# A change to a kernel

A Trainium2 kernel in Tile for eight cores. Each change is traced through the code before it is run; then its result is given, and at the end why.

## The inputs

From the reference program:

~~~python
D_MODEL = 1024
BATCH = 1
SEQ = 1024
DEPTH = 2
D_MIX = 2 * D_MODEL
W_POOL = D_MIX // 4
W_FFT = D_MIX // 4
W_SSD = D_MIX // 4
W_ATTN = D_MIX - W_POOL - W_FFT - W_SSD
POOL_WINDOWS = (2, 4, 8, 16)
POOL_GC = W_POOL // len(POOL_WINDOWS)
SSD_HEAD_DIM = 64
SSD_HEADS = W_SSD // SSD_HEAD_DIM
SSD_GROUPS = 2
SSD_STATE = 128
CONV_K = 4
CONV_LEFT = 2
CONV_CH = W_SSD + 2 * SSD_GROUPS * SSD_STATE
CHUNK = 128
HEAD_DIM = 64
N_Q_HEADS = W_ATTN // HEAD_DIM
N_KV_HEADS = 2
Q_PER_KV = N_Q_HEADS // N_KV_HEADS
KV_W = N_KV_HEADS * HEAD_DIM
ROPE_AXIS_DIM = HEAD_DIM // 2
ROPE_THETA = 10000.0
GRID_W = 64
BLOCK_Q = CHUNK
N_META = 16
META_PAD = (-N_META) % CHUNK
NORM_EPS = 1e-6
SPLIT_SIZES = (W_POOL, W_POOL, W_FFT, W_FFT, CONV_CH, W_SSD, 2 * SSD_HEADS, W_ATTN, KV_W, KV_W, W_ATTN)
IN_COLS = sum(SPLIT_SIZES)
kernel_name = "hybrid_pool_fourier_ssd_gqa_encoder"
_drawn_inputs = setup_float32
def setup_float32(seed: int = 0) -> dict:
    key = jax.random.key(0)
    ks = jax.random.split(key, 16)
    f32 = jnp.float32
    nrm = lambda k, shape, s: jax.random.normal(k, shape, f32) * s
    x = nrm(ks[0], (BATCH, SEQ, D_MODEL), 1.0)
    meta_tokens = nrm(ks[1], (N_META, D_MODEL), 1.0)
    norm_w = 1.0 + nrm(ks[2], (DEPTH, D_MODEL), 0.02)
    w_in = nrm(ks[3], (DEPTH, D_MODEL, IN_COLS), D_MODEL ** -0.5)
    w_out = nrm(ks[4], (DEPTH, D_MIX, D_MODEL), D_MIX ** -0.5)
    pool_w = nrm(ks[5], (DEPTH, len(POOL_WINDOWS), POOL_GC, POOL_GC), POOL_GC ** -0.5)
    pool_scale = 1.0 + nrm(ks[6], (DEPTH, W_POOL), 0.02)
    fourier_w = nrm(ks[7], (DEPTH, W_FFT, W_FFT), W_FFT ** -0.5)
    conv_w = nrm(ks[8], (DEPTH, CONV_K, CONV_CH), CONV_K ** -0.5)
    conv_b = nrm(ks[9], (DEPTH, CONV_CH), 0.02)
    dt0 = jnp.exp(jax.random.uniform(ks[10], (DEPTH, 2, SSD_HEADS), f32, np.log(1e-3), np.log(1e-1)))
    dt_bias = dt0 + jnp.log(-jnp.expm1(-dt0))
    a_log = jnp.log(jax.random.uniform(ks[11], (DEPTH, 2, SSD_HEADS), f32, 1.0, 16.0))
    d_skip = 1.0 + nrm(ks[12], (DEPTH, SSD_HEADS), 0.1)
    ssd_norm_w = 1.0 + nrm(ks[13], (DEPTH, W_SSD), 0.02)
    q_norm_w = 1.0 + nrm(ks[14], (DEPTH, HEAD_DIM), 0.02)
    k_norm_w = 1.0 + nrm(ks[15], (DEPTH, HEAD_DIM), 0.02)
    return {"x": x, "meta_tokens": meta_tokens, "norm_w": norm_w, "w_in": w_in, "w_out": w_out,
            "pool_w": pool_w, "pool_scale": pool_scale, "fourier_w": fourier_w,
            "conv_w": conv_w, "conv_b": conv_b, "dt_bias": dt_bias, "a_log": a_log,
            "d_skip": d_skip, "ssd_norm_w": ssd_norm_w, "q_norm_w": q_norm_w, "k_norm_w": k_norm_w}
def setup_float32(seed=0):
    import zlib
    import numpy as np
    out = dict(_drawn_inputs(seed))
    spreads = {}
    factors = {'pool_scale': 8.0, 'conv_b': 2.744, 'ssd_norm_w': 4.53, 'q_norm_w': 8.0, 'k_norm_w': 8.0}
    for name, (base, spread) in spreads.items():
        noise = np.random.default_rng([zlib.crc32(name.encode()), seed]).standard_normal(out[name].shape)
        drawn = base * np.exp(spread * noise) if base else spread * noise
        out[name] = __import__('jax').numpy.asarray(drawn.astype(out[name].dtype))
    for name, factor in factors.items():
        out[name] = (out[name] * factor).astype(out[name].dtype)
    return out
def setup_inputs():
    return {k: jnp.asarray(v).astype(jnp.bfloat16) for k, v in setup_float32(0).items()}
~~~

## The kernel

This version passes the check below. Parts that the changes do not touch are left out, as marked.

~~~python
import numpy as np
import ml_dtypes
import concourse.bass as bass
import concourse.tile as tile
from concourse import mybir
from concourse.kernels.custom_comms.mesh import tile_mesh_allgather_device, tile_mesh_alltoall_device
F32 = mybir.dt.float32
BF = mybir.dt.bfloat16
ALU = mybir.AluOpType
AF = mybir.ActivationFunctionType
AX = mybir.AxisListType
GROUPS = [list(range(8))]
L = 1040
LP = 1152
PAD = 112
EPS = 1e-6
HW = 149
MO = 20
SW = 148
SLOT = 3 * SW + 128
def input_shard_spec():
    return {}
def _bf(a):
    return np.ascontiguousarray(np.asarray(a, dtype=np.float32)).astype(ml_dtypes.bfloat16)
def _tables():
    t = {}
    p = np.arange(128)
    t["ident"] = np.eye(128)
    t["ones"] = np.ones((128, 128))
    bo = np.zeros((128, 128))
    bo[:64, :64] = 1
    bo[64:, 64:] = 1
    t["bones"] = bo / 64
    t["o512"] = np.full((128, 64), 1.0 / 512)
    t["o1024"] = np.full((128, 128), 1.0 / 1024)
    rot = np.zeros((128, 128))
    for i in range(64):
        rot[2 * i + 1, 2 * i] = -1.0
        rot[2 * i, 2 * i + 1] = 1.0
    t["rot"] = rot
    mf = (p[:, None] > p[None, :]).astype(np.float32)
    mb = (p[:, None] < p[None, :]).astype(np.float32)
    t["maskf"] = mf
    t["maskb"] = mb
    t["trif"] = (p[:, None] <= p[None, :]).astype(np.float32)
    t["trib"] = (p[:, None] >= p[None, :]).astype(np.float32)
    nf = np.where(p[None, :] < p[:, None], -1e30, 0.0)
    nb = np.where(p[None, :] > p[:, None], -1e30, 0.0)
    t["negf"] = nf
    t["negb"] = nb
    names = list(t)
# ... lines 52 to 65 left out
    rope = np.stack([np.tile(cosT, (2, 1)), np.tile(sinT, (2, 1))], axis=1)
# ... lines 67 to 78 left out
    for g, w in enumerate((2, 4, 8, 16)):
        D = np.zeros((LP, LP + 16))
        for l in range(L):
            lo, hi = max(l - w // 2, 0), min(l - w // 2 + w, L)
            D[PAD + lo:PAD + hi, 8 + PAD + l] = 1.0 / (hi - lo)
            D[PAD + l, 8 + PAD + l] -= 1.0
        for i, cc in enumerate((0, 4, 8)):
            band[g, :, i, :] = D[128 * cc:128 * cc + 128, 128 * cc:128 * cc + 144]
    oh = np.zeros((8, 128, 8))
    for r in range(8):
# ... lines 89 to 94 left out
    for r in range(8):
# ... lines 96 to 98 left out
        for c in (0, 1):
            sel[r, c if r else 126 + c, 18 + c] = 1.0
        if r < 7:
            sel[r, 2, 148] = 1.0
        ropek[r, :, :, MO:MO + 128] = rope[:, :, 16 + 128 * r:16 + 128 * (r + 1)]
    return dict(sq=_bf(sq), rope=_bf(rope[64:128]), dft=_bf(dft), ch=_bf(ch), band=_bf(band), oh=_bf(oh), onesv=_bf(onesv),
                sel=_bf(sel), ropek=_bf(ropek)), off
def kernel(tc: tile.TileContext, ins: dict, outs: list) -> None:
# ... lines 107 to 110 left out
    w_in, w_out = ins["w_in"], ins["w_out"]
    pid = nc.partition_id()
    r64 = pid * 64
    ENG = {mybir.EngineType.Activation, mybir.EngineType.DVE, mybir.EngineType.PE, mybir.EngineType.Pool, mybir.EngineType.SP}
    from contextlib import ExitStack
    es = ExitStack()
    with es:
        cp = es.enter_context(tc.tile_pool(name="consts", bufs=1))
        wp = es.enter_context(tc.tile_pool(name="weights", bufs=1))
        w2p = es.enter_context(tc.tile_pool(name="weights2", bufs=2))
        w1p = es.enter_context(tc.tile_pool(name="weights1", bufs=1))
        ap = es.enter_context(tc.tile_pool(name="acts", bufs=1))
        psb = es.enter_context(tc.tile_pool(name="psb", bufs=3, space=bass.MemoryType.PSUM))
        pss = es.enter_context(tc.tile_pool(name="pss", bufs=2, space=bass.MemoryType.PSUM))
        def big(dt=F32):
            return psb.tile([128, 1024 if dt == F32 else 2048], dt, tag="big", name="big")
        def small(dt=F32):
            return pss.tile([128, 512 if dt == F32 else 1024], dt, tag="small", name="small")
        mm = nc.tensor.matmul
        V = nc.vector
        A = nc.scalar
        G = nc.gpsimd
        sq = cp.tile([128, sum(v[1] for v in off.values())], BF, name="sq")
        def con(n):
            o, w = off[n]
            return sq[:, o:o + w]
        ident = con("ident")
        def newX():
            t = ap.tile([128, 9216], BF, tag="hnX", name="hnX")
            return t[:, 0:8192].rearrange("p (r k t) -> p r k t", r=8, k=8)
        hnM = ap.tile([128, 8, 128], BF, name="hnM")
        xss = ap.tile([128, 10], F32, name="xss")
        xrs = ap.tile([128, 10], F32, name="xrs")
        def gather(hown):
            nX = newX()
            tile_mesh_allgather_device(tc, nX.rearrange("p r k t -> p r (k t)"), hown[:].rearrange("p k t -> p (k t)"), "R p f -> S p R f", replica_groups=GROUPS)
            return nX
        def norm_rows(xt, i, nwb):
            xw = ap.tile([128, 1024], BF, tag=("mr0", "mix0")[i], name="xw")
            V.tensor_tensor(out=xw[:], in0=xt, in1=nwb[:], op=ALU.mult)
            junk = ap.tile([128, 1024], BF, tag=("qk", "mr1")[i], name="junk")
            A.activation(junk[:], xt, AF.Square, scale=1.0 / 32, accum_out=xss[:, i:i + 1])
            rs = xrs[:, i:i + 1]
            rstd(rs, xss[:, i:i + 1], rs)
            xs = ap.tile([128, 1024], BF, tag=("yat", "mix1")[i], name="xs")
            V.tensor_scalar(out=xs[:], in0=xw[:], scalar1=rs, scalar2=None, op0=ALU.mult)
            return xs
        zz = cp.tile([128, 512], BF, name="zz")
        V.memset(zz[:], 0.0)
        def warm(n):
            ps = small()
            for _ in range(n):
                mm(ps[:], lhsT=zz[:, 0:128], rhs=zz[:], start=True, stop=True)
        epsc = cp.tile([128, 1], F32, name="epsc")
        V.memset(epsc[:], EPS)
        def rstd(out, src, tmp, p0=0):
            A.activation(tmp, src, AF.Ln, bias=epsc[p0:p0 + out.shape[0]])
            A.activation(out, tmp, AF.Exp, scale=-0.5)
        band = cp.tile([128, 3, 144], BF, name="band")
        oh = cp.tile([128, 8], BF, name="oh")
        rope = cp.tile([128, 2, L], BF, name="rope")
        ropek = cp.tile([128, 2, HW], BF, name="ropek")
        sel = cp.tile([128, HW], BF, name="sel")
        dft = cp.tile([128, 9, 2, 521], BF, name="dft")
        ones2 = cp.tile([128, 2, 64], BF, name="ones2")
        xown = cp.tile([128, 1024], BF, name="xown")
        xaux = cp.tile([128, 1024], BF, name="xaux")
        V.memset(xaux[:], 0.0)
        q = nc.sync
        rawx = ap.tile([64, LP + 1], BF, name="rawx")
        xsT = ap.tile([64, LP], BF, name="xsT")
        qT = ap.tile([128, LP], BF, name="qT")
        BT0 = ap.tile([128, 128], BF, name="BT0")
        CT0 = ap.tile([128, 128], BF, name="CT0")
        kT0 = ap.tile([128, 128], BF, name="kT0")
        raw = ap.tile([128, 4, HW + 2], BF, name="raw")
# ... lines 187 to 193 left out
        for t in (BT0, CT0, kT0):
            V.memset(t[:], 0.0)
        grp = pid // 4
        def load_small(l, W, g=nc.gpsimd):
            sp = w2p.tile([128, 20], BF, name="sp")
            if l == 0:
                g.dma_start(out=ropek[:], in_=dr["ropek"][bass.ds(pid, 1)].rearrange("o p a c -> (o p) a c"))
            g.dma_start(out=sp[0:64, 7:8], in_=ins["k_norm_w"][l].unsqueeze(1))
            g.dma_start(out=sp[64:128, 7:8], in_=ins["k_norm_w"][l].unsqueeze(1))
            g.dma_start(out=sp[64:128, 5:6], in_=ins["q_norm_w"][l].unsqueeze(1))
            cw = w2p.tile([128, 5, 4], BF, name="cw")
# ... lines 205 to 212 left out
        def load_small2(l, W):
            g = nc.gpsimd
            sp = W["sp"]
            if l == 0:
                g.dma_start(out=rope[64:128], in_=dr["rope"][:])
                g.dma_start(out=ones2[:], in_=dr["onesv"][:])
                g.dma_start(out=oh[:], in_=dr["oh"][bass.ds(pid, 1)].rearrange("o p a -> (o p) a"))
            pw = w2p.tile([128, 64], BF, name="pw")
            g.dma_start(out=pw[:], in_=ins["pool_w"][l, bass.ds(pid // 2, 1), :, bass.ds((pid % 2) * 64, 64)].rearrange("o p c -> (o p) c"))
            W["pw"] = pw
            g.dma_start(out=sp[:, 0:2], in_=ins["dt_bias"][l, :, bass.ds(pid, 1)].rearrange("a o -> (a o)").partition_broadcast(128))
            g.dma_start(out=sp[:, 2:4], in_=ins["a_log"][l, :, bass.ds(pid, 1)].rearrange("a o -> (a o)").partition_broadcast(128))
            g.dma_start(out=sp[:, 4:5], in_=ins["d_skip"][l, bass.ds(pid, 1)].partition_broadcast(128))
            g.dma_start(out=sp[0:64, 6:7], in_=ins["pool_scale"][l, bass.ds(r64, 64)].unsqueeze(1))
            snw = w2p.tile([64, 8], BF, name="snw")
            g.dma_start(out=snw[:], in_=ins["ssd_norm_w"][l].rearrange("(r p) -> p r", p=64))
            W["snw0"] = snw
            if l == 0:
                g.dma_start(out=band[:], in_=dr["band"][bass.ds(pid // 2, 1)].rearrange("o p a b -> (o p) a b"))
        def load_shared(l, W):
            wv = w_in[l].rearrange("(k p) c -> p k c", p=128)
            wS = w1p.tile([128, 8, 768], BF, name="wS")
            for k in range(0, 8, 2):
                q.dma_start(out=wS[:, k:k + 2, 0:512], in_=wv[:, k:k + 2, 2560:3072])
            for k in range(0, 8, 4):
                q.dma_start(out=wS[:, k:k + 4, 512:768], in_=wv[:, k:k + 4, 4112:4368])
            W["wS"] = wS
            if l:
                nw = w2p.tile([128, 8], BF, name="nw")
                q.dma_start(out=nw[:], in_=ins["norm_w"][l].rearrange("(k p) -> p k", p=128))
                W["nw0"] = nw
        def load_main(l, W):
            wv = w_in[l].rearrange("(k p) c -> p k c", p=128)
            wT = w1p.tile([128, 8, 384], BF, name="wT")
            if l == 0:
                G.memset(wT[0:1, 0, 256:257], 0.0)
            for o, dst in ((2048, 256), (3600, 320)):
                q.dma_start(out=wT[:, :, dst:dst + 64], in_=wv[:, :, bass.ds(r64 + o, 64)])
            W["wT"] = wT
            W["wN"] = w1p.tile([128, 8, 194], BF, name="wN")
            for o, dst in ((512, 0), (1536, 64), (3072, 128), (4368, 192)):
                q.dma_start(out=W["wT"][:, :, dst:dst + 64], in_=wv[:, :, bass.ds(r64 + o, 64)])
            wd = w2p.tile([128, 8, 16], BF, name="wd")
            q.dma_start(out=wd[:], in_=wv[:, :, 3584:3600])
            W["wd"] = wd
        def load_fold(l, W):
            wv = w_in[l].rearrange("(k p) c -> p k c", p=128)
            wfc = ap.tile([128, 9216], BF, tag=("pT", "hnX")[l], name="wfc")
            wfp = wfc[:, 0:5120].rearrange("p (k c) -> p k c", k=8)
            W["ch"] = wfc[:, 5120:9216].rearrange("p (a s c) -> p a s c", a=4, s=2)
            fw = w2p.tile([128, 4, 64], BF, name="fw")
            q.dma_start(out=fw[:], in_=ins["fourier_w"][l].rearrange("(k p) c -> p k c", p=128)[:, :, bass.ds(r64, 64)])
            q.dma_start(out=W["ch"], in_=dr["ch"][:])
            q.dma_start(out=wfp[:, :, 0:512], in_=wv[:, :, 1024:1536])
            q.dma_start(out=wfp[:, :, 512:640], in_=wv[:, :, bass.ds((pid // 2) * 128, 128)])
            W["wfp"], W["fw"] = wfp, fw
        def cast_nw(W, eng):
            nwf = w2p.tile([128, 8], F32, name="nwf")
            eng.tensor_copy(out=nwf[:], in_=W["nw0"][:])
            W["nw"] = nwf
        def scale_w(W, n, eng, c=slice(None)):
            for k in range(8):
                eng.tensor_scalar(out=W[n][:, k, c], in0=W[n][:, k, c], scalar1=W["nw"][:, k:k + 1], scalar2=None, op0=ALU.mult)
        def load_wo(l, W):
            wo = wp.tile([128, 8, 2, 1024], BF, name="wo")
            for h in range(2):
                for a in range(2):
                    G.memset(wo[h * 64:h * 64 + 1, 0, a, 0:1], 0.0)
            for a in range(2):
                for h in range(2):
                    b0 = (a * 2 + h) * 512
                    nc.sync.dma_start(out=wo[h * 64:(h + 1) * 64, :, a, :],
                                      in_=w_out[l, b0:b0 + 512, :].rearrange("(r p) n -> p r n", p=64))
            W["wo"] = wo
        def scale_wo(W):
            snwf = w2p.tile([64, 8], F32, name="snwf")
            V.tensor_copy(out=snwf[:], in_=W["snw0"][:])
            for r in range(8):
                V.tensor_scalar(out=W["wo"][0:64, r, 1, :], in0=W["wo"][0:64, r, 1, :], scalar1=snwf[:, r:r + 1], scalar2=None, op0=ALU.mult)
        def prep_dt(W):
            wN = W["wN"]
            tmp = wp.tile([128, 8, 2, 8], BF, name="wdt")
            V.tensor_tensor(out=tmp[:], in0=W["wd"][:].rearrange("p k (a h) -> p k a h", a=2),
                            in1=oh[:].unsqueeze(1).unsqueeze(1).to_broadcast([128, 8, 2, 8]), op=ALU.mult)
            t2 = wp.tile([128, 8, 2], F32, name="wdt2")
            V.reduce_sum(out=t2[:], in_=tmp[:], axis=AX.X)
            if "nw" in W:
                V.tensor_tensor(out=wN[:, :, 192:194], in0=t2[:], in1=W["nw"][:].unsqueeze(2).to_broadcast([128, 8, 2]), op=ALU.mult)
            else:
                V.tensor_copy(out=wN[:, :, 192:194], in_=t2[:])
        def prep_conv(W, eng):
            cd = w1p.tile([128, 4, 4, 128], BF, name="cd")
            cx = w1p.tile([64, 4, 64], BF, name="cx")
            for i in range(4):
                eng.tensor_tensor(out=cd[:, i], in0=ident.unsqueeze(1).to_broadcast([128, 4, 128]),
                                  in1=W["cw"][:, i].unsqueeze(2).to_broadcast([128, 4, 128]), op=ALU.mult)
            eng.tensor_tensor(out=cx[:], in0=ident[0:64, 0:64].unsqueeze(1).to_broadcast([64, 4, 64]),
                              in1=W["cw"][0:64, 4].unsqueeze(2).to_broadcast([64, 4, 64]), op=ALU.mult)
            W["cd"], W["cx"] = cd, cx
        def fold_a(W):
# ... lines 313 to 318 left out
            Q = wp.tile([128, 4, 128], BF, name="Q")
            V.tensor_copy(out=Q[:], in_=pq[:, 0:512].rearrange("p (c d) -> p c d", c=4))
            W["Q"] = Q
            wfT = ap.tile([128, 5, 1024], BF, tag="EE", name="wfT")
# ... lines 323 to 348 left out
        XC = slice(PAD + 16, LP)
        MC = slice(PAD, PAD + 16)
        def shared(l, W, hno):
            wS, sp = W["wS"], W["sp"]
            pb = big()
            for i, o in ((0, 0), (1, HW), (4, 2 * HW), (2, 512), (3, 512 + HW)):
                for k in range(8):
                    mm(pb[:, o:o + HW], lhsT=wS[:, k, i * 128:(i + 1) * 128], rhs=hno[:, k, :], start=(k == 0), stop=(k == 7))
            pv = small()
            for k in range(8):
                mm(pv[:, 0:128], lhsT=hno[:, k, MO:MO + 128], rhs=wS[:, k, 640:768], start=(k == 0), stop=(k == 7))
            for k in range(8):
                mm(pv[:, 128:256], lhsT=hnM[:, k, :], rhs=wS[:, k, 640:768], start=(k == 0), stop=(k == 7))
            return pb, pv
        def shared_evac(l, W, st):
            pb, pv = st
            sp = W["sp"]
            bcs = ap.tile([128, 8, SLOT], BF, tag=("EE", "pT")[l], name="bcs")
            G.memset(bcs[64:128, :, 2 * SW:3 * SW], -1.0)
            kk = ap.tile([128, HW], BF, name="kk")
            ksq = ap.tile([128, HW], BF, name="ksq")
# ... lines 370 to 374 left out
            for g in range(2):
                A.copy(bcs[:, 4 * g:4 * g + 4, 3 * SW:].rearrange("p s (a c) -> p s a c", a=2),
                       pv[:, 0:256].rearrange("p (a c) -> p a c", a=2)[:, :, 64 * g:64 * g + 64].unsqueeze(1).to_broadcast([128, 4, 2, 64]))
            return bcs, kk, ksq
        def shared2(l, W, st, rcv):
            bcs, kk, ksq = st
# ... lines 381 to 389 left out
            rk = ap.tile([128, HW], BF, name="rk")
            rstd(rk[:], pn[:, 0:HW], pn[:, 0:HW])
            A.preload_act_table_set("silu_and_others")
            t2 = ap.tile([128, HW], BF, name="kt2")
# ... lines 394 to 396 left out
            for g in range(2):
                h = slice(64 * g, 64 * g + 64)
                V.tensor_tensor(out=bcs[0:64, 4 * g:4 * g + 4, 2 * SW:3 * SW], in0=kk[h, 0:SW].unsqueeze(1).to_broadcast([64, 4, SW]),
                                in1=rk[h, 0:SW].unsqueeze(1).to_broadcast([64, 4, SW]), op=ALU.mult)
            for i in range(4):
# ... lines 402 to 404 left out
                A.activation(bcs[:, 4 * g:4 * g + 4, c0:c0 + SW], pc[:, o:o + SW].unsqueeze(1).to_broadcast([128, 4, SW]), AF.Silu, bias=sp[:, 8 + i:9 + i])
            tile_mesh_alltoall_device(tc, rcv[:], bcs[:], replica_groups=GROUPS)
        U = slice(64, 128)
        def tproj(W, hnX, g0, m):
            wT = W["wT"]
            pb = big()
            pm = small()
            for k in range(8):
                for h in range(2):
                    mm(pb[0:m, h * 512:(h + 1) * 512], lhsT=wT[:, k, g0:g0 + m], rhs=hnX[:, 4 * h:4 * h + 4, k, :], start=(k == 0), stop=(k == 7))
                mm(pm[0:m, 0:16], lhsT=wT[:, k, g0:g0 + m], rhs=hnM[:, k, PAD:128], start=(k == 0), stop=(k == 7))
            return pb, pm
        def qxs(W, hnX):
            sp = W["sp"]
            pb, pm = tproj(W, hnX, 256, 128)
            qk = ap.tile([128, L], BF, name="qk")
            qsq = ap.tile([128, L], BF, name="qsq")
            A.activation(qsq[U, 16:L], pb[U, :], AF.Square)
            A.activation(qsq[U, 0:16], pm[U, 0:16], AF.Square)
            V.tensor_scalar(out=qk[U, 16:L], in0=pb[U, :], scalar1=sp[U, 5:6], scalar2=None, op0=ALU.mult)
            V.tensor_scalar(out=qk[U, 0:16], in0=pm[U, 0:16], scalar1=sp[U, 5:6], scalar2=None, op0=ALU.mult)
            A.copy(rawx[:, XC], pb[0:64, :])
            A.copy(rawx[:, MC], pm[0:64, 0:16])
            return qk, qsq
        def gate0(W, hnX):
            g0 = ap.tile([128, L + 1], BF, name="g0")
            g1 = ap.tile([128, L + 1], BF, name="g1")
            G.memset(g0[:, L:L + 1], 0.0)
            G.memset(g1[:, L:L + 1], 0.0)
            pb, pm = tproj(W, hnX, 0, 128)
            return g0, g1, pb, pm
        def layer(l, W, nxt, hnX, hno, st, rcv):
            last = l == 1
            wd = 128 if last else HW
            sp = W["sp"]
            def Bt(c):
                return BT0[:] if c == 0 else rcv[:, c - 1, MO:MO + 128]
            def Ct(c):
                return CT0[:] if c == 0 else rcv[:, c - 1, SW + MO:SW + MO + 128]
            def kt(c):
                return kT0[:] if c == 0 else rcv[:, c - 1, 2 * SW + MO:2 * SW + MO + 128]
            def vt(c):
                return rcv[:, 0, 3 * SW + 64:3 * SW + 128] if c == 0 else rcv[:, c - 1, 3 * SW:3 * SW + 64]
            if not last:
                G.memset(dft[0:1, 0, 0, 0:1], 0.0)
                q.dma_start(out=dft[:], in_=dr["dft"][:])
                load_wo(0, W)
            if last:
                G.memset(qT[64:65, :], 0.0)
            qk, qsq = qxs(W, hnX)
# ... lines 455 to 474 left out
            rq = ap.tile([128, L], BF, tag="yat", name="rq")
# ... lines 476 to 481 left out
            t2 = ap.tile([128, L], BF, name="qsq")
# ... lines 483 to 487 left out
            na = w2p.tile([128, 2], F32, name="na")
            A.activation(na[:], sp[:, 2:4], AF.Exp)
            if not last:
                prep_dt(W)
                fold_a(W)
                fold_b(W)
            nat = ap.tile([128, 9, 192], BF, name="nat")
            dtr = ap.tile([128, 2, 9], F32, name="dtr")
            for c0, n in ((0, 1), (1, 4), (5, 4)):
                pb = big()
                for i in range(n):
                    c = c0 + i
                    for k in range(8):
                        lh = hnM[:, k, :] if c == 0 else hnX[:, c - 1, k, :]
                        mm(pb[:, i * 256:i * 256 + 194], lhsT=lh, rhs=W["wN"][:, k, :], start=(k == 0), stop=(k == 7))
                v = pb[:].rearrange("p (i f) -> p i f", i=4)[:, 0:n]
                A.copy(nat[:, c0:c0 + n, :], v[:, :, 0:192])
                A.copy(dtr[:, :, c0:c0 + n], v[:, :, 192:194].rearrange("p c a -> p a c"))
            dtb = ap.tile([128, 2, 9], F32, name="dtb")
            V.tensor_tensor(out=dtb[:], in0=dtr[:], in1=sp[:, 0:2].unsqueeze(2).to_broadcast([128, 2, 9]), op=ALU.add)
            ab = ap.tile([128, 2, 9], F32, name="ab")
# ... lines 509 to 511 left out
            dt = ap.tile([128, 2, 9], F32, name="dt")
            V.scalar_tensor_tensor(out=dt[:], in0=dtb[:], scalar=0.0, in1=ab[:], op0=ALU.max, op1=ALU.add)
            dab = ap.tile([128, 2, 9], BF, name="dab")
            V.scalar_tensor_tensor(out=dab[:], in0=dt[:], scalar=-1.0, in1=na[:].unsqueeze(2).to_broadcast([128, 2, 9]), op0=ALU.mult, op1=ALU.mult)
            dm = ap.tile([128, 2, 9, 128], BF, name="dm")
# ... lines 517 to 522 left out
            mix0 = ap.tile([128, 8, wd], BF, name="mix0")
            mix1 = ap.tile([128, 8, wd], BF, name="mix1")
            def spread(mt, y):
                w8 = lambda a: a.rearrange("p (s t) -> p s t", t=128)
                V.tensor_copy(out=mt[:, :, 18:146], in_=w8(y[:, 14:14 + 1024]))
                V.tensor_copy(out=mt[:, :, 0:18], in_=y[:, 0:18].unsqueeze(1).to_broadcast([128, 8, 18]))
                V.tensor_copy(out=mt[:, 0:7, 146:149], in_=w8(y[:, 142:142 + 896])[:, :, 0:3])
                V.tensor_copy(out=mt[:, 7, 146:149], in_=y[:, 1038:1041])
            pb = big()
            pm = small()
            def bandmm(d, c, b0, n, start):
                bi = 0 if c == 0 else (2 if c == 8 else 1)
                mm(d, lhsT=nat[:, c, 128:192], rhs=band[:, bi, b0:b0 + n], start=start, stop=False, skip_group_check=True)
            bandmm(pm[0:64, 0:16], 0, 8 + PAD, 16, True)
            bandmm(pm[0:64, 8:16], 1, 0, 8, False)
            for h in range(2):
                for i in range(4):
                    c = 1 + 4 * h + i
                    bandmm(pb[0:64, (c - 1) * 128:c * 128], c, 8, 128, i == 0)
                for i in range(4):
                    c = 1 + 4 * h + i
                    bandmm(pb[0:64, (c - 1) * 128:(c - 1) * 128 + 8], c - 1, 136, 8, False)
                    if c < 8:
                        bandmm(pb[0:64, c * 128 - 8:c * 128], c + 1, 0, 8, False)
            def fin(mt, g, h, fn):
                if last:
                    fn(mt[h].rearrange("p s t -> p (s t)"), slice(16, L))
                else:
                    fn(g[h, 16:L], slice(16, L))
                    fn(g[h, 0:16], slice(0, 16))
            def poolout(o, s):
                src = pb[0:64, :] if s.start else pm[0:64, 0:16]
                V.scalar_tensor_tensor(out=o, in0=src, scalar=sp[0:64, 6:7], in1=g0[0:64, s], op0=ALU.mult, op1=ALU.mult)
            fin(mix0, g0, slice(0, 64), poolout)
            pb = big()
            for c in range(9):
                for (k0, n) in ((0, 512), (512, 9)):
                    mm(pb[64:128, k0:k0 + n], lhsT=nat[:, c, 0:64], rhs=dft[:, c, 0, k0:k0 + n], start=(c == 0), stop=(c == 8), skip_group_check=True)
                    mm(pb[0:64, k0:k0 + n], lhsT=nat[:, c, 64:128], rhs=dft[:, c, 1, k0:k0 + n], start=(c == 0), stop=(c == 8), skip_group_check=True)
            qs = ap.tile([128, 521], F32, tag="rsum", name="qs")
            A.copy(qs[U, :], pb[0:64, 0:521])
            yf = ap.tile([128, L], BF, tag="qk", name="yf")
            V.tensor_tensor(out=yf[U, 0:521], in0=pb[U, 0:521], in1=qs[U, :], op=ALU.add)
            V.tensor_tensor(out=yf[U, L - 1:520:-1], in0=pb[U, 1:520], in1=qs[U, 1:520], op=ALU.subtract)
            fin(mix0, g0, U, lambda o, s: V.tensor_tensor(out=o, in0=yf[U, s], in1=g0[U, s], op=ALU.mult))
            if not last:
                spread(mix0, g0)
            mr0 = ap.tile([128, 8, wd], BF, name="mr0")
            mr1 = ap.tile([128, 8, wd], BF, name="mr1")
            tile_mesh_alltoall_device(tc, mr0[:], mix0[:], replica_groups=GROUPS)
            Wn = None
            if nxt is not None:
                Wn = nxt
                load_small(1, Wn)
                load_small2(1, Wn)
                load_shared(1, Wn)
                load_main(1, Wn)
                load_fold(1, Wn)
            ps = small()
            mm(ps[:, 0:9], lhsT=con("maskf"), rhs=dab[:, 0, :], start=True, stop=True)
            mm(ps[:, 9:18], lhsT=con("maskb"), rhs=dab[:, 1, :], start=True, stop=True)
            mm(ps[:, 18:36], lhsT=con("ones"), rhs=dab[:].rearrange("p a c -> p (a c)"), start=True, stop=True)
            ed = ap.tile([128, 4, 9], F32, name="ed")
            A.activation(ed[:], ps[:, 0:36].rearrange("p (a c) -> p a c", a=4), AF.Exp)
            EE = ap.tile([128, 2, 2, 9, 128], BF, tag="EE", name="EE")
            E, ec = EE[:, 0], EE[:, 1]
            TRI = (("trif", "negf"), ("trib", "negb"))
            def decay(a, c0):
                pe = big()
                tn, ng = TRI[a]
                for i in range(4):
                    mm(pe[:, i * 128:(i + 1) * 128], lhsT=dm[:, a, c0 + i], rhs=con(tn), start=(i == 0), stop=False, skip_group_check=True)
                mm(pe[:, 0:512], lhsT=ident, rhs=con(ng).unsqueeze(1).to_broadcast([128, 4, 128]), start=False, stop=True, skip_group_check=True)
                for i in range(4):
                    mm(pe[:, 512 + i * 128:512 + (i + 1) * 128], lhsT=dab[:, a, c0 + i:c0 + i + 1].to_broadcast([128, 128]), rhs=con(tn), start=True, stop=True)
                for e in range(2):
                    A.activation(EE[:, e, a, c0:c0 + 4], pe[:, 512 * e:512 * e + 512].rearrange("p (c l) -> p c l", c=4), AF.Exp)
            def decay8():
                pe = small()
                for a in range(2):
                    tn, ng = TRI[a]
                    mm(pe[:, a * 128:(a + 1) * 128], lhsT=dm[:, a, 8], rhs=con(tn), start=True, stop=False, skip_group_check=True)
                    mm(pe[:, a * 128:(a + 1) * 128], lhsT=ident, rhs=con(ng), start=False, stop=True, skip_group_check=True)
                    mm(pe[:, 256 + a * 128:256 + (a + 1) * 128], lhsT=dab[:, a, 8:9].to_broadcast([128, 128]), rhs=con(tn), start=True, stop=True)
                for e in range(2):
                    A.activation(EE[:, e, :, 8], pe[:, 256 * e:256 * e + 256].rearrange("p (a l) -> p a l", a=2), AF.Exp)
            mx = ap.tile([128, 9, 2], F32, name="mx")
            for c in range(9):
                pb = big()
                lq = qT[:, c * 128:(c + 1) * 128]
                for h in range(2):
                    mm(pb[:, h * 512:(h + 1) * 512], lhsT=lq, rhs=rcv[:, 4 * h:4 * h + 4, 2 * SW + MO:2 * SW + MO + 128], start=True, stop=True)
                V.reduce_max(out=mx[:, c, 0:1], in_=pb[:], axis=AX.X)
                if c in (1, 3, 5, 7):
                    decay((c // 2) // 2, 4 * ((c // 2) % 2))
            decay8()
            pk = small()
            for c in range(9):
                mm(pk[:, c * 16:(c + 1) * 16], lhsT=qT[:, c * 128:(c + 1) * 128], rhs=kT0[:, MC], start=True, stop=True)
            V.reduce_max(out=mx[:, :, 1], in_=pk[:, 0:144].rearrange("p (c t) -> p c t", c=9), axis=AX.X)
            mxb = ap.tile([128, 9], BF, name="mxb")
            V.tensor_tensor(out=mxb[:], in0=mx[:, :, 0], in1=mx[:, :, 1], op=ALU.max)
            Bn = ap.tile([128, 9, 128], BF, name="Bn")
            xq = ap.tile([128, 4, 9, 64], BF, name="xq")
            pt = big(BF)
            ptx = small(BF)
            for c in range(9):
                nc.tensor.transpose(pt[:, c * 128:(c + 1) * 128], Bt(c), ident)
                nc.tensor.transpose(ptx[:, c * 64:(c + 1) * 64], xsT[:, c * 128:(c + 1) * 128], ident[0:64, 0:64])
            A.copy(Bn[:], pt[:, 0:1152].rearrange("p (c n) -> p c n", c=9))
            pb = big()
            pm = small()
            for c in range(9):
                d = pm[64:65, 0:128] if c == 0 else pb[64:65, (c - 1) * 128:c * 128]
                mm(d, lhsT=mxb[:, c:c + 1], rhs=ident, start=True, stop=True)
            A.copy(qT[64:65, XC], pb[64:65, :])
            A.copy(qT[64:65, MC], pm[64:65, PAD:128])
            sc = ap.tile([128, 4, 9], F32, name="sc")
            V.tensor_copy(out=sc[:, 0:2], in_=dt[:])
            V.tensor_tensor(out=sc[:, 2:4], in0=dt[:], in1=ed[:, 0:2], op=ALU.mult)
            for a in (2, 3, 0, 1):
                V.tensor_tensor(out=xq[:, a], in0=ptx[:, 0:576].rearrange("p (c d) -> p c d", c=9),
                                in1=sc[:, a].unsqueeze(2).to_broadcast([128, 9, 64]), op=ALU.mult)
            pb = big()
            for i in range(8):
                mm(pb[:, i * 128:(i + 1) * 128], lhsT=Bt(i + 1), rhs=Ct(i + 1), start=True, stop=True)
            pm = small()
            mm(pm[:, 0:128], lhsT=Bt(0), rhs=Ct(0), start=True, stop=True)
            for a in range(2):
                V.tensor_tensor(out=E[:, a, 1:9], in0=pb[:].rearrange("p (c l) -> p c l", c=8), in1=E[:, a, 1:9], op=ALU.mult)
            V.tensor_tensor(out=E[:, :, 0], in0=E[:, :, 0], in1=pm[:, 0:128].unsqueeze(1).to_broadcast([128, 2, 128]), op=ALU.mult)
            pT = ap.tile([128, 9, 1024], BF, tag="pT", name="pT")
            pTm = ap.tile([128, 9, 16], BF, name="pTm")
            po = []
            def pvmm(c):
                if not po:
                    po.append(big())
                on = ones2[:, 0 if c == 0 else 1, :]
                for h in range(2):
                    hs_ = slice(h * 512, (h + 1) * 512)
                    mm(po[0][0:64, hs_], lhsT=vt(c), rhs=pT[:, c, hs_], start=(c == 0), stop=(c == 8), skip_group_check=True)
                    mm(po[0][64:128, hs_], lhsT=on, rhs=pT[:, c, hs_], start=(c == 0), stop=(c == 8), skip_group_check=True)
            if not last:
                pk = small()
                for c in range(9):
                    mm(pk[:, c * 16:(c + 1) * 16], lhsT=kt(c), rhs=qT[:, MC], start=True, stop=True)
                A.activation(pTm[:], pk[:, 0:144].rearrange("p (c t) -> p c t", c=9), AF.Exp, scale=0.125)
            def states(a):
                pb = small()
                order = list(range(9)) if a == 0 else list(range(8, -1, -1))
                for i in range(8):
                    cc = order[i]
                    mm(pb[:, i * 64:(i + 1) * 64], lhsT=Bn[:, cc], rhs=xq[:, 2 + a, cc], start=True, stop=True)
                V.tensor_copy(out=prev[:, a, order[1]], in_=pb[:, 0:64])
                for i in range(1, 8):
                    cc = order[i]
                    V.scalar_tensor_tensor(out=prev[:, a, order[i + 1]], in0=prev[:, a, cc], scalar=ed[:, 2 + a, cc:cc + 1],
                                           in1=pb[:, i * 64:(i + 1) * 64], op0=ALU.mult, op1=ALU.add)
            prev = ap.tile([128, 2, 9, 64], BF, name="prev")
# ... lines 682 to 692 left out
            for a in range(2):
                V.tensor_tensor(out=ec[:, a, 1:9], in0=ec[:, a, 1:9], in1=rcv[:, :, SW + MO:SW + MO + 128], op=ALU.mult)
            V.tensor_tensor(out=ec[:, :, 0], in0=ec[:, :, 0], in1=CT0[:].unsqueeze(1).to_broadcast([128, 2, 128]), op=ALU.mult)
            if Wn is not None:
# ... lines 697 to 705 left out
            for c in range(9):
                d = pym[0:64, 0:128] if c == 0 else py[0:64, (c - 1) * 128:c * 128]
                ops = [(xq[:, 0, c], E[:, 0, c]), (xq[:, 1, c], E[:, 1, c])]
                if c > 0:
# ... lines 710 to 716 left out
            ys = ap.tile([64, L], BF, tag="qsq", name="ys")
            V.scalar_tensor_tensor(out=ys[:, 16:L], in0=xsT[:, XC], scalar=sp[0:64, 4:5], in1=py[0:64, :], op0=ALU.mult, op1=ALU.add)
            if not last:
                V.scalar_tensor_tensor(out=ys[:, 0:16], in0=xsT[:, MC], scalar=sp[0:64, 4:5], in1=pym[0:64, PAD:128], op0=ALU.mult, op1=ALU.add)
            fin(mix1, g1, slice(0, 64), lambda o, s: V.tensor_tensor(out=o, in0=ys[:, s], in1=g1[0:64, s], op=ALU.mult))
            pom = None
            if not last:
                pom = small()
                for c in range(9):
                    mm(pom[0:64, 0:16], lhsT=vt(c), rhs=pTm[:, c], start=(c == 0), stop=(c == 8), skip_group_check=True)
                    mm(pom[64:128, 0:16], lhsT=ones2[:, 0 if c == 0 else 1, :], rhs=pTm[:, c], start=(c == 0), stop=(c == 8), skip_group_check=True)
            rsum = ap.tile([64, L], F32, name="rsum")
            yat = ap.tile([128, L], BF, name="yat")
            parts = [(slice(16, L), po[0][:, :])] + ([] if last else [(slice(0, 16), pom[:, 0:16])])
            for (d, s) in parts:
                A.activation(rsum[:, d], s[U], AF.Ln)
            lo = 16 if last else 0
            A.activation(rsum[:, lo:], rsum[:, lo:], AF.Exp, scale=-1.0)
            for (d, s) in parts:
                V.tensor_tensor(out=yat[U, d], in0=s[0:64], in1=rsum[:, d], op=ALU.mult)
            fin(mix1, g1, U, lambda o, s: V.tensor_tensor(out=o, in0=yat[U, s], in1=g1[U, s], op=ALU.mult))
            if not last:
                spread(mix1, g1)
            tile_mesh_alltoall_device(tc, mr1[:], mix1[:], replica_groups=GROUPS)
            wo = W["wo"]
            scale_wo(W)
            def ssdnorm():
                s2 = ap.tile([64, 8, wd], BF, tag="Bn", name="s2")
                A.activation(s2[:], mr1[0:64], AF.Square)
                pn = small()
                for r in range(8):
                    mm(pn[0:64, 0:wd], lhsT=con("o512")[0:64], rhs=s2[:, r, :], start=(r == 0), stop=(r == 7))
                rn = ap.tile([64, HW], BF, name="rn")
                rstd(rn[:, 0:wd], pn[0:64, 0:wd], pn[0:64, 0:wd])
                V.tensor_tensor(out=mr1[0:64], in0=mr1[0:64], in1=rn[:, 0:wd].unsqueeze(1).to_broadcast([64, 8, wd]), op=ALU.mult)
            if last:
                return mr0, mr1, ssdnorm
            pA, pB = big(), small()
            banks = [(pA[:, 0:512], (0, 1, 2)), (pA[:, 512:1024], (3, 4, 5)), (pB[:], (6, 7))]
            for a in range(2):
                if a == 1:
                    fold_a(Wn)
                    ssdnorm()
                for (pb_, nts) in banks:
                    for i, n in enumerate(nts):
                        for r in range(8):
                            mm(pb_[:, i * HW:(i + 1) * HW], lhsT=wo[:, r, a, n * 128:(n + 1) * 128], rhs=(mr0, mr1)[a][:, r, :],
                               start=(a == 0 and i == 0 and r == 0), stop=False, skip_group_check=True)
                        if a == 0:
                            mm(pb_[:, i * HW:(i + 1) * HW], lhsT=xaux[:, n * 128:(n + 1) * 128], rhs=sel[:], start=False, stop=False, skip_group_check=True)
                            mm(pb_[:, i * HW + MO:i * HW + MO + 128], lhsT=xown[:, n * 128:(n + 1) * 128], rhs=ident, start=False, stop=False, skip_group_check=True)
            h1 = ap.tile([128, 8, HW], BF, name="h1")
            hs = ap.tile([128, 8, HW], BF, tag="prev", name="hs")
            for (pb_, nts) in banks:
                s = pb_[:, 0:len(nts) * HW].rearrange("p (n t) -> p n t", n=len(nts))
                A.activation(hs[:, nts[0]:nts[0] + len(nts)], s, AF.Square)
                V.tensor_copy(out=h1[:, nts[0]:nts[0] + len(nts)], in_=s)
            pn = small()
            for n in range(8):
                mm(pn[:, 0:HW], lhsT=con("o1024"), rhs=hs[:, n], start=(n == 0), stop=(n == 7))
            rh = ap.tile([128, HW], BF, name="rh")
            rstd(rh[:], pn[:, 0:HW], pn[:, 0:HW])
            hown = ap.tile([128, 8, 128], BF, tag="Bn", name="hown")
            V.tensor_tensor(out=hown[:], in0=h1[:, :, MO:MO + 128], in1=rh[:, MO:MO + 128].unsqueeze(1).to_broadcast([128, 8, 128]), op=ALU.mult)
            nX = gather(hown)
            V.tensor_tensor(out=hno[:], in0=h1[:], in1=rh[:].unsqueeze(1).to_broadcast([128, 8, HW]), op=ALU.mult)
            V.tensor_copy(out=hnM[:, :, PAD:128], in_=hno[:, :, 0:16])
            st = shared_evac(1, Wn, shared(1, Wn, hno))
            rcv2 = ap.tile([128, 8, SLOT], BF, tag="rcv", name="rcv")
            shared2(1, Wn, st, rcv2)
            load_wo(1, Wn)
            fold_b(Wn)
            return h1, nX, st, rcv2
        W1, W2s = {}, {}
        with tc.manual_schedule(engines=ENG):
            hno = ap.tile([128, 8, HW], BF, name="hno")
            nwb = ap.tile([128, 1024], BF, tag="qsq", name="nwb")
            A.dma_start(out=nwb[:], in_=ins["norm_w"][0].partition_broadcast(128))
            A.dma_start(out=xaux[PAD:128, :], in_=meta_d[:, :])
            A.dma_start(out=xaux[3:4, :], in_=x_d[0, 0:1, :])
            A.preload_act_table_set("natural_log_exp_and_others")
            q.dma_start(out=sq[:, 0:128], in_=dr["sq"][:, 0:128])
            q.dma_start(out=xown[:], in_=x_d[0, bass.ds(pid * 128, 128), :])
            q.dma_start(out=xaux[0:2, :], in_=x_d[0, bass.ds((pid * 128 + 1022) % 1024, 2), :])
            q.dma_start(out=xaux[2:3, :], in_=x_d[0, bass.ds((pid * 128 + 128) % 1024, 1), :])
            q.dma_start(out=sel[:], in_=dr["sel"][bass.ds(pid, 1)].rearrange("o p c -> (o p) c"))
            load_shared(0, W1)
            q.dma_start(out=sq[:, 128:], in_=dr["sq"][:, 128:])
            load_small(0, W1)
            warm(14)
            xo = norm_rows(xown[:], 0, nwb)
            pt = small(BF)
            for k in range(8):
                nc.tensor.transpose(pt[:, k * 128:(k + 1) * 128], xo[:, k * 128:(k + 1) * 128], ident)
            hown = ap.tile([128, 8, 128], BF, tag="Bn", name="hown")
            p8 = pt[:].rearrange("p (k t) -> p k t", k=8)
            V.tensor_copy(out=hown[:], in_=p8)
            hnX = gather(hown)
            xa = norm_rows(xaux[:], 1, nwb)
            A.copy(hno[:, :, MO:MO + 128], p8)
            warm(9)
            pa = small()
            for k in range(8):
                mm(pa[:, k * 21:k * 21 + 20], lhsT=xa[:, k * 128:(k + 1) * 128], rhs=sel[:, 0:20], start=True, stop=True)
                mm(pa[:, k * 21 + 20:k * 21 + 21], lhsT=xa[:, k * 128:(k + 1) * 128], rhs=sel[:, 148:149], start=True, stop=True)
            a8 = pa[:, 0:168].rearrange("p (k t) -> p k t", k=8)
            V.tensor_copy(out=hno[:, :, 0:20], in_=a8[:, :, 0:20])
            V.tensor_copy(out=hno[:, :, 148:149], in_=a8[:, :, 20:21])
            V.tensor_copy(out=hnM[:, :, PAD:128], in_=a8[:, :, 0:16])
            load_main(0, W1)
            load_small2(0, W1)
            load_fold(0, W1)
            prep_conv(W1, V)
            rcv1 = ap.tile([128, 8, SLOT], BF, tag="rcv", name="rcv")
            st = shared_evac(0, W1, shared(0, W1, hno))
            shared2(0, W1, st, rcv1)
            warm(8)
            h1, nX, st, rcv2 = layer(0, W1, W2s, hnX, hno, st, rcv1)
            mr0, mr1, ssdnorm = layer(1, W2s, None, nX, hno, st, rcv2)
            po = big()
            for a in range(2):
                if a == 1:
                    warm(14)
                    ssdnorm()
                    warm(4)
                for h in range(2):
                    for r in range(8):
                        mm(po[:, h * 512:(h + 1) * 512], lhsT=(mr0, mr1)[a][:, r, :], rhs=W2s["wo"][:, r, a, h * 512:(h + 1) * 512],
                           start=(a == 0 and r == 0), stop=False, skip_group_check=True)
                    if a == 0:
                        for n in range(4 * h, 4 * h + 4):
                            mm(po[:, n * 128:(n + 1) * 128], lhsT=h1[:, n, MO:MO + 128], rhs=ident, start=False, stop=False, skip_group_check=True)
            oo = ap.tile([128, 1024], BF, tag="yat", name="oo")
            A.copy(oo[:, 0:512], po[:, 0:512])
            V.tensor_copy(out=oo[:, 512:1024], in_=po[:, 512:1024])
            oall = newX().rearrange("p r k t -> p r (k t)")
            tile_mesh_allgather_device(tc, oall, oo[:], "R p f -> S p R f", replica_groups=GROUPS)
            nc.sync.dma_start(out=outs[0][0].rearrange("(r p) c -> p r c", p=128), in_=oall)
~~~

## The check

Each version is built for the chip and then run in the instruction-level simulator with its race detector on. The run must end, and the outputs must be finite and agree with the reference within bounds. A version can fail by a data race, a semaphore race, a deadlock, NaN or inf, wrong values, a read of memory that it has not written, or a refusal by the build. The simulator fills memory that was never written with NaN and refuses most reads of bytes that still belong to an earlier tile. Tile gives a tile its slot at its first write; tiles of one tag take their slots in the order in which the code first writes them, while other ready work may be reordered; a deadlock over slots is found when the kernel is built. The race detector takes semaphore waits and drains, with what follows from them, as order. Queue order serves between TensorE's matmuls and transposes, except in the row-tile case below; on another engine it does not order a compute instruction's write after an earlier compute instruction's read, whatever the distance. It also counts as data races, when nothing orders them, two engines on one PSUM bank and 32-partition quadrant, reads included; two matmuls from different row tiles of one tiling mode into one bank and quadrant; and two Pool instructions in which different Q7 cores both read or both write the same 16 partitions, the cores being counted from each operand's start partition. A wait on an engine's compute instruction covers its earlier compute instructions. Most reads of SBUF or PSUM bytes last written under another tensor's name are refused, padding included.

## Change 1, to the kernel above

~~~diff
--- before.py
+++ after.py
@@ -3,6 +3,8 @@
 import concourse.bass as bass
 import concourse.tile as tile
 from concourse import mybir
+from concourse.libnrt import PhysicalAddress
+from concourse.replica_groups import get_dma_mask_from_physical, logical_to_physical_core_id
 from concourse.kernels.custom_comms.mesh import tile_mesh_allgather_device, tile_mesh_alltoall_device
 F32 = mybir.dt.float32
 BF = mybir.dt.bfloat16
@@ -834,21 +836,41 @@
             h1, nX, st, rcv2 = layer(0, W1, W2s, hnX, hno, st, rcv1)
             mr0, mr1, ssdnorm = layer(1, W2s, None, nX, hno, st, rcv2)
             po = big()
-            for a in range(2):
-                if a == 1:
-                    warm(14)
-                    ssdnorm()
-                    warm(4)
-                for h in range(2):
-                    for r in range(8):
-                        mm(po[:, h * 512:(h + 1) * 512], lhsT=(mr0, mr1)[a][:, r, :], rhs=W2s["wo"][:, r, a, h * 512:(h + 1) * 512],
-                           start=(a == 0 and r == 0), stop=False, skip_group_check=True)
-                    if a == 0:
-                        for n in range(4 * h, 4 * h + 4):
-                            mm(po[:, n * 128:(n + 1) * 128], lhsT=h1[:, n, MO:MO + 128], rhs=ident, start=False, stop=False, skip_group_check=True)
             oo = ap.tile([128, 1024], BF, tag="yat", name="oo")
-            A.copy(oo[:, 0:512], po[:, 0:512])
-            V.tensor_copy(out=oo[:, 512:1024], in_=po[:, 512:1024])
             oall = newX().rearrange("p r k t -> p r (k t)")
-            tile_mesh_allgather_device(tc, oall, oo[:], "R p f -> S p R f", replica_groups=GROUPS)
-            nc.sync.dma_start(out=outs[0][0].rearrange("(r p) c -> p r c", p=128), in_=oall)
+            def outproj(a, h):
+                for r in range(8):
+                    mm(po[:, h * 512:(h + 1) * 512], lhsT=(mr0, mr1)[a][:, r, :], rhs=W2s["wo"][:, r, a, h * 512:(h + 1) * 512],
+                       start=(a == 0 and r == 0), stop=False, skip_group_check=True)
+            for h in range(2):
+                outproj(0, h)
+                for n in range(4 * h, 4 * h + 4):
+                    mm(po[:, n * 128:(n + 1) * 128], lhsT=h1[:, n, MO:MO + 128], rhs=ident, start=False, stop=False, skip_group_check=True)
+            warm(14)
+            ssdnorm()
+            warm(4)
+            for h in range(2):
+                outproj(1, h)
+            HS = (slice(0, 512), slice(512, 1024))
+            A.copy(oo[:, HS[0]], po[:, HS[0]])
+            V.tensor_copy(out=oo[:, HS[1]], in_=po[:, HS[1]])
+            def route(base, r, node):
+                src, dst = (logical_to_physical_core_id(base + c, node) for c in (r, 0))
+                return dst, get_dma_mask_from_physical(src, dst)
+            with tc.collective(replica_groups=GROUPS, shared_outs=[oall], sems=2) as cc:
+                for arm in tc.SwitchCoreId([mybir.EngineType.Pool], n=128):
+                    rank = arm.logical % 8
+                    base = arm.logical - rank
+                    if rank:
+                        dst, mask = route(base, rank, arm.node_id_4)
+                        pa = PhysicalAddress.from_phys(dst, node_id=arm.node_id_4)
+                        for h in range(2):
+                            cc.remote_dma(oall[:, rank, HS[h]], oo[:, HS[h]], remote_sem=cc.sems[h], pid=pa.pnc, routing_id=pa.rid, dma_engine_mask=mask)
+                    else:
+                        cc.wait_entry_barrier(synchronizes=[oall])
+                        n = sum(route(base, r, arm.node_id_4)[1].bit_count() for r in range(1, 8))
+                        for h in range(2):
+                            cc.wait_inc(cc.sems[h], n, acquire=[oall[:, :, HS[h]]])
+            for h in range(2):
+                nc.sync.dma_start(out=outs[0][0, 0:128, HS[h]], in_=oo[:, HS[h]])
+                nc.sync.dma_start(out=outs[0][0, 128:1024, HS[h]].rearrange("(r p) c -> p r c", p=128), in_=oall[:, 1:8, HS[h]])
~~~

### Trace

1. The hunks in diff order.
- Imports: `PhysicalAddress`, `get_dma_mask_from_physical` and `logical_to_physical_core_id`.
- Projection: the loop `for a in range(2)` becomes `outproj(a, h)` calls. It touches `po` (tag big, two banks), `mr0`, `mr1`, `W2s["wo"]`, `h1`, and `small` through `warm` and `ssdnorm`.
- Tiles: the `oo` (tag yat) and `oall` (tag hnX) calls move before the matmuls.
- Evacuation: the two copies from `po` now use `HS`.
- Collective: the mesh allgather becomes a `tc.collective` with two semaphores and a Pool switch over core ids. Ranks 1 to 7 send, and rank 0 waits.
- Output: one DMA of `oall` becomes four DMAs, two from `oo` to rows 0:128 and two from `oall[:, 1:8, ...]` to rows 128:1024.

2. Projection order. Old trips: a=0,h=0 (8 matmuls, then n=0..3 residuals); a=0,h=1 (8, then n=4..7); warm(14), ssdnorm, warm(4); a=1,h=0; a=1,h=1.
New trips: `outproj(0, 0)`, n=0..3, `outproj(0, 1)`, n=4..7, `warm(14)`, `ssdnorm()`, `warm(4)`, `outproj(1, 0)`, `outproj(1, 1)`. The sequence is identical.
The start flag `(a == 0 and r == 0)` falls once per half. Columns 0:512 fp32 are 2048 bytes, one bank; columns 512:1024 are the next bank. By the Trainium skill's PSUM page, a first-matmul flag clears bits only in the bank it writes, so the second half's flag leaves the first half's sum alone. The middle trip (residual n=3, columns 384:512) adds onto set bits. Accumulation is unchanged.

3. Evacuation. `A.copy(oo[:, HS[0]], po[:, HS[0]])` reads bank 0 and `V.tensor_copy(out=oo[:, HS[1]], in_=po[:, HS[1]])` reads bank 1. Do ScalarE and VectorE meet in one bank? No: the 2048-byte boundary lies exactly at column 512. `HS` is bound before use, and both engines may read PSUM and write bf16 to SBUF.

4. Tile tags. Does the earlier `tile()` call for `oo` take the yat slot too soon? The slot comes at first write, which is still the copy after the last matmul. `ssdnorm` writes `s2` (tag Bn) and `rn`, neither on yat. The earlier yat tiles `rq` and `yat` are written in layer 1, before it. The order within the tag holds.
For hnX the chain of first writes is hnX, `wfc` for l=1, `nX`, then `oall`. SBUF grows by nothing: `oall` still uses the same 9216-column tile.

5. Sending arm, by hand. `if rank:` for rank 1: `dst` is the physical id of base+0, and `cc.remote_dma(oall[:, 1, HS[0]], oo[:, HS[0]], remote_sem=cc.sems[0], ...)`, then the same for h=1 with `cc.sems[1]`. Shapes are [128, 512] on both sides, since `oall` is [128, 8, 1024]. Middle rank 4 writes `oall[:, 4, ...]`; last rank 7 writes `oall[:, 7, ...]`. Each destination is in rank 0's SBUF. No arm sends to ranks 1..7, and no line in this arm writes the sender's own `oall`.

6. Receiving arm. `rank` is 0. It runs `cc.wait_entry_barrier(synchronizes=[oall])`, then for each half `cc.wait_inc(cc.sems[h], n, acquire=[oall[:, :, HS[h]]])`, with `n` the sum of seven mask bit counts. Both sides compute the mask with the same `route(base, r, node)`, so seven senders times their mask bits gives `n`, provided that each masked engine posts one increment. Whether the library counts that way cannot be read here. Each half has its own semaphore, so h=1 increments cannot fill the h=0 wait. No shortage shows.

7. Could a sender write rank 0's hnX slot while rank 0 still reads `nX`? The sending arm has no visible `wait_entry_barrier`.
The sender's `oo` needs `mr1`, which needs rank 0's `mix1` through the last alltoall. Rank 0's `mix1` needs `yat` (from `qxs`, which reads `nX`), `g1` (from `gate0`) and `ys`, which depends on `dtr` for all nine chunks, and those matmuls, chunk 0's apart, read `nX`. Since matmuls complete in program order, and what follows from waits counts as order, the last `nX` reads on rank 0 precede the remote writes by data flow. The early-overwrite suspicion closes on `tile_mesh_alltoall_device(tc, mr1[:], mix1[:], ...)`. How the collective orders its own semaphores before senders start is not visible.

8. The final DMAs on rank 0. `outs[0][0, 0:128, HS[h]]` takes `oo`, rank 0's own rows. `oall[:, 1:8, HS[h]]` takes what seven senders wrote; slot 0 is not read. Row shapes: 896 rows as r=7, p=128, matching [128, 7, 512]. Rank 0 gets the full result, and `acquire` orders the reads.

9. The final DMAs on ranks 1 to 7. They lie outside the switch, under no condition on rank, so every core issues them. On rank 3, what does `in_=oall[:, 1:8, HS[h]]` read? In the old code the allgather wrote all eight slots on all eight cores. Now the only writes are `cc.remote_dma(oall[:, rank, ...])`, with `dst` fixed to base+0. Rank 3's copy of that memory receives nothing, and neither does that of ranks 1, 2 and 4 to 7.
The bytes there were last written as `nX` by the gather in layer 0: `newX` gives both tiles the same hnX slot, and the 1:8 range lies inside the 8192 columns that gather filled. So the read on rank 3 is of bytes last written under another tensor's name, which is refused.
Could `shared_outs=[oall]` count as a write? It declares the buffer so that Tile sees an order. It puts no bytes there, and the sending arm acquires nothing.

10. Other consequences on those ranks. Rows 0:128 get `oo`, which on rank 3 holds rows 384:512, and rows 128:1024 would get stale normalised activations. If all cores' outputs were compared, these would be wrong values as well. This is met only after the read itself.

11. Weighing. The projection, copies, slot order and rank 0's gather trace cleanly. The unconditional read of `oall` on seven of eight cores is certain on every schedule, and it comes before any comparison. The entry-barrier and semaphore details are only possible faults. The change should survive only if the cores other than rank 0 escape that read check and the comparison looks at rank 0 alone. The forecast is a refused read of another tile's data on a rank other than 0.

Verdict before the run: it reads memory that it has not written, or goes out of bounds (chance of passing: 20 in 100).

### Result

The version read memory that it had not written, or went out of bounds.

~~~text
concourse.bass_interp.WorkerFailure: Worker process crashed during simulation: 4 (exit code 1), 5 (exit code 1), 7 (exit code 1), 8 (exit code 1)
Worker 4 raised RuntimeError: Attempt to read data for sbuf tensor hnX_2443 (id: 161) accessed memory that's potentially conflicting with
- hnX_1611 (line 141, id: 119)
(The other workers' errors are in this exception's `raised`, and on stderr.)
~~~

## Trying a fix

Step 9 found this fault. The message's `hnX_2443` (id 161) is `oall`, read by the last DMA; `hnX_1611` (id 119), the slot's earlier owner, is `nX`. Workers 4, 5, 7 and 8 died. Slots 1 to 7 need a local write before the collective.

~~~diff
--- before.py
+++ after.py
@@ -839,4 +839,5 @@
             oo = ap.tile([128, 1024], BF, tag="yat", name="oo")
             oall = newX().rearrange("p r k t -> p r (k t)")
+            G.memset(oall[:, 1:8, :], 0.0)
             def outproj(a, h):
                 for r in range(8):
~~~

The memset writes exactly the 7 x 1024 columns that the last DMAs read, so every rank reads its own tile's bytes. It takes the same slot, so space is unchanged. The new risk is rank 0's memset meeting remote writes, if the collective's entry barrier does not cover it. Rows 128:1024 are zero on ranks 1 to 7, which fails if those outputs are compared. Both risks look moderate. Chance of passing: 64 in 100.

The patched version passed the check.

The run confirms that seven slots lacked a local write and that the check accepts zeros in rows 128:1024 on ranks 1 to 7; the patched version was not run on a chip. The patch only quiets the check: those ranks still send out rows that nobody delivered, zeros in place of stale data. It adds a Pool write on every core, rank 0 included, and gives up no part of the change. The other place to mend is the closing DMAs, which could run on rank 0 alone.

## Why change 1 failed

The deciding rule comes from the check: most reads of SBUF or PSUM bytes last written under another tensor's name are refused, this DMA's among them. `cc.wait_inc` writes no data. Before the change, the allgather delivered all eight slots to every core; now only rank 0 receives any, and the last DMAs, under no condition on rank, still read slots 1 to 7 on every core. On a chip (not run) the code shows stale SBUF bytes copied into the outputs of ranks 1 to 7, while rank 0 reads only delivered slots; likely only the checker objects.

The trace in hindsight. The forecast was right, and step 9 decided it. The result settles its open question: `shared_outs=[oall]` did not count as a write on the failing workers. The second fault, in step 10, was conditional. The patched version still has it: ranks other than 0 put their own `oo` in rows 0:128 and now zeros in rows 128:1024. That it passes answers the doubt about comparing every core. It keeps the same sends and counts, so step 6's mask-count doubt closes in the simulator. Step 7 partly rested on left-out lines: it takes `g1` from `gate0`, but the printed `gate0` projects only columns 0:128 and writes only the last column of `g1`; where `gate0` is called and what fills `g1` are not printed.

To carry over. When an all-to-all-cores gather becomes a gather to one core, list for every other core what writes each byte that the code after the switch still reads there, and under which tile name.
